# Score matmuls of the neighbourhood attention: order of the two heads' products and their PSUM banks

A Trainium2 kernel in Tile, reviewed for correctness before it was run.

## The reference

~~~python
import jax
import jax.numpy as jnp
from jax import lax
import numpy as np
D_MODEL = 2048
BATCH = 1
SEQ = 512
DEPTH = 1
GRID_W = 64
CTX_LEN = 256
EPS = 1e-6
NEG_INF = -1e30
CONV_CH = D_MODEL // 4
CONV_K = 31
NA_HEADS = 16
NA_HD = D_MODEL // 32
NA_DIM = NA_HEADS * NA_HD
NA_KH_MAX = 8
NA_KW = 16
NA_QB = 16
NA_KB = 32
HG_HEADS = 4
HG_DK = D_MODEL // 16
HG_DV = HG_DK
HG_DIM = HG_HEADS * HG_DK
HG_CHUNK = 64
MIX_DIM = CONV_CH + NA_DIM + HG_DIM
OFF_NA = 2 * CONV_CH
OFF_HG = OFF_NA + 3 * NA_DIM
IN_DIM = OFF_HG + 5 * HG_DIM
N_GROUPS = 4
EXP_PER_GROUP = 8
N_EXPERTS = N_GROUPS * EXP_PER_GROUP
TOP_K = 2
D_EXPERT = D_MODEL // 4
MOE_BLOCK = 128
kernel_name = "hybrid_conv_natten_hgrn2_hmoe_dit"
def _rmsnorm(x, g):
    xf = x.astype(jnp.float32)
    y = xf * lax.rsqrt(jnp.mean(xf * xf, axis=-1, keepdims=True) + EPS)
    return (y * g.astype(jnp.float32)).astype(x.dtype)
def _layernorm(x, g, b):
    xf = x.astype(jnp.float32)
    mu = jnp.mean(xf, axis=-1, keepdims=True)
    var = jnp.mean(jnp.square(xf - mu), axis=-1, keepdims=True)
    y = (xf - mu) * lax.rsqrt(var + EPS) * g.astype(jnp.float32) + b.astype(jnp.float32)
    return y.astype(x.dtype)
def _conv_module(u, w_dw, b_dw, ln_g, ln_b):
    a, gate = jnp.split(u, 2, axis=-1)
    h = a * jax.nn.sigmoid(gate)
    h = lax.conv_general_dilated(
        h, w_dw[:, None, :].astype(h.dtype), window_strides=(1,),
        padding=[(CONV_K // 2, CONV_K // 2)],
        dimension_numbers=("NWC", "WIO", "NWC"), feature_group_count=CONV_CH)
    h = h + b_dw.astype(h.dtype)
    return jax.nn.silu(_layernorm(h, ln_g, ln_b))
def _na_col_tables():
    nb = GRID_W // NA_QB
    qcol = np.arange(GRID_W).reshape(nb, NA_QB)
    kstart = np.clip(np.arange(nb) * NA_QB - NA_KW // 2, 0, GRID_W - NA_KB)
    kcol = kstart[:, None] + np.arange(NA_KB)[None, :]
    wstart = np.clip(qcol - NA_KW // 2, 0, GRID_W - NA_KW)
    dcol = kcol[:, None, :] - qcol[:, :, None]
    ok = (kcol[:, None, :] >= wstart[:, :, None]) & (kcol[:, None, :] < wstart[:, :, None] + NA_KW)
    dcol_idx = np.clip(dcol + NA_KW - 1, 0, 2 * NA_KW - 2)
    return kcol, dcol_idx, ok
def _na_latent(q, k, v, kc, vc, rpb):
    B, T, H, hd = q.shape
    rows = T // GRID_W
    kh = min(NA_KH_MAX, rows)
    nb = GRID_W // NA_QB
    kcol, dcol_idx, ok = _na_col_tables()
    scale = hd ** -0.5
    col_bias = jnp.where(ok, rpb.astype(jnp.float32)[:, :, dcol_idx], NEG_INF)
    qg = jnp.moveaxis(q.reshape(B, rows, nb, NA_QB, H, hd), 1, 0)
    kg = k.reshape(B, rows, GRID_W, H, hd)
    vg = v.reshape(B, rows, GRID_W, H, hd)
    def row_block(args):
        r, q_r = args
        sr = jnp.clip(r - kh // 2, 0, rows - kh)
        k_b = lax.dynamic_slice_in_dim(kg, sr, kh, axis=1)[:, :, kcol]
        v_b = lax.dynamic_slice_in_dim(vg, sr, kh, axis=1)[:, :, kcol]
        drow = sr + jnp.arange(kh) - r
        bias = jnp.take(col_bias, drow + NA_KH_MAX - 1, axis=1).transpose(0, 2, 3, 1, 4)
        s_win = jnp.einsum("bjqhd,brjkhd->bhjqrk", q_r, k_b).astype(jnp.float32) * scale + bias[None]
        s_ctx = jnp.einsum("bjqhd,bchd->bhjqc", q_r, kc).astype(jnp.float32) * scale
        s = jnp.concatenate([s_win.reshape(B, H, nb, NA_QB, kh * NA_KB), s_ctx], axis=-1)
        p = jax.nn.softmax(s, axis=-1).astype(v.dtype)
        p_win = p[..., : kh * NA_KB].reshape(B, H, nb, NA_QB, kh, NA_KB)
        p_ctx = p[..., kh * NA_KB:]
        return (jnp.einsum("bhjqrk,brjkhd->bjqhd", p_win, v_b)
                + jnp.einsum("bhjqc,bchd->bjqhd", p_ctx, vc))
    o = lax.map(row_block, (jnp.arange(rows), qg))
    return jnp.moveaxis(o, 0, 1).reshape(B, T, H * hd)
def _ctx_attn(q, k, v):
    B, L, H, hd = q.shape
    s = jnp.einsum("bqhd,bkhd->bhqk", q, k).astype(jnp.float32) * hd ** -0.5
    p = jax.nn.softmax(s, axis=-1).astype(v.dtype)
    return jnp.einsum("bhqk,bkhd->bqhd", p, v).reshape(B, L, H * hd)
def _heads(a):
    B, T, _ = a.shape
    return a.astype(jnp.float32).reshape(B, T, HG_HEADS, -1).transpose(0, 2, 1, 3)
def _hgrn_gates(z, lb):
    logf = jnp.logaddexp(jnp.log(lb), jnp.log1p(-lb) + jax.nn.log_sigmoid(z))
    return logf, -jnp.expm1(logf)
def _hgrn_scan(q, k, v, logf, s0):
    B, H, T, DK = q.shape
    DV = v.shape[-1]
    n = T // HG_CHUNK
    def chunks(a):
        return a.reshape(B, H, n, HG_CHUNK, a.shape[-1]).transpose(2, 0, 1, 3, 4)
    tri = jnp.tril(jnp.ones((HG_CHUNK, HG_CHUNK), dtype=bool))[:, :, None]
    def step(S, inp):
        qc, kc, vc, lf = inp
        b = jnp.cumsum(lf, axis=2)
        diff = b[:, :, :, None, :] - b[:, :, None, :, :]
        decay = jnp.exp(jnp.where(tri, diff, -jnp.inf))
        att = jnp.einsum("bhtk,bhsk,bhtsk->bhts", qc, kc, decay)
        o = (jnp.einsum("bhts,bhsv->bhtv", att, vc)
             + jnp.einsum("bhtk,bhkv->bhtv", qc * jnp.exp(b), S))
        b_last = b[:, :, -1, :]
        S = (jnp.exp(b_last)[..., None] * S
             + jnp.einsum("bhsk,bhsv->bhkv", kc * jnp.exp(b_last[:, :, None, :] - b), vc))
        return S, o
    S, o = lax.scan(step, s0, (chunks(q), chunks(k), chunks(v), chunks(logf)))
    return o.transpose(1, 2, 0, 3, 4).reshape(B, H, T, DV), S
def _hgrn_readout(o, g, norm_g):
    B, H, T, DV = o.shape
    o = o * lax.rsqrt(jnp.mean(o * o, axis=-1, keepdims=True) + EPS)
    o = o.transpose(0, 2, 1, 3).reshape(B, T, H * DV) * norm_g.astype(jnp.float32)
    return (o * jax.nn.silu(g.astype(jnp.float32))).astype(g.dtype)
def _hgrn_branch(ul, uc, lb, norm_g, with_ctx):
    def prep(u):
        q, i, zf, zb, g = jnp.split(u, 5, axis=-1)
        return jax.nn.silu(_heads(q)), _heads(i), _heads(zf), _heads(zb), g
    ql, il, zfl, zbl, gl = prep(ul)
    qc, ic, zfc, zbc, gc = prep(uc)
    lb = lb.astype(jnp.float32)
    lb_f = lb[0].reshape(HG_HEADS, 1, HG_DK)
    lb_b = lb[1].reshape(HG_HEADS, 1, HG_DK)
    s0 = jnp.zeros((ul.shape[0], HG_HEADS, HG_DK, HG_DV), jnp.float32)
    def flip(a):
        return a[:, :, ::-1]
    lf, kf = _hgrn_gates(zfc, lb_f)
    oc_f, sc_f = _hgrn_scan(qc, kf, ic, lf, s0)
    lf, kf = _hgrn_gates(zfl, lb_f)
    ol_f, _ = _hgrn_scan(ql, kf, il, lf, sc_f)
    lbk, kb = _hgrn_gates(flip(zbc), lb_b)
    oc_b, sc_b = _hgrn_scan(flip(qc), kb, flip(ic), lbk, s0)
    lbk, kb = _hgrn_gates(flip(zbl), lb_b)
    ol_b, _ = _hgrn_scan(flip(ql), kb, flip(il), lbk, sc_b)
    out_l = _hgrn_readout(ol_f + flip(ol_b), gl, norm_g)
    out_c = _hgrn_readout(oc_f + flip(oc_b), gc, norm_g) if with_ctx else None
    return out_l, out_c
def _hier_moe(h, w_rg, b_rg, w_re, b_re, w1, w3, w2):
    N, D = h.shape
    pg = jax.nn.softmax((h @ w_rg).astype(jnp.float32) + b_rg.astype(jnp.float32), axis=-1)
    p_grp, grp = lax.top_k(pg, 1)
    le = ((h @ w_re).astype(jnp.float32) + b_re.astype(jnp.float32)).reshape(N, N_GROUPS, EXP_PER_GROUP)
    le = jnp.take_along_axis(le, grp[:, :, None], axis=1)[:, 0]
    p_exp, idx = lax.top_k(jax.nn.softmax(le, axis=-1), TOP_K)
    p_exp = p_exp / jnp.sum(p_exp, axis=-1, keepdims=True)
    eid = (grp * EXP_PER_GROUP + idx).reshape(-1).astype(jnp.int32)
    wt = (p_grp * p_exp).reshape(-1)
    A = N * TOP_K
    tok = jnp.arange(A, dtype=jnp.int32) // TOP_K
    nblk = -(-A // MOE_BLOCK) + N_EXPERTS
    P = nblk * MOE_BLOCK
    cnt = jax.ops.segment_sum(jnp.ones((A,), jnp.int32), eid, num_segments=N_EXPERTS)
    pcnt = (cnt + MOE_BLOCK - 1) // MOE_BLOCK * MOE_BLOCK
    pend = jnp.cumsum(pcnt)
    pstart = pend - pcnt
    start = jnp.cumsum(cnt) - cnt
    order = jnp.argsort(eid)
    se = eid[order]
    dst = pstart[se] + (jnp.arange(A, dtype=jnp.int32) - start[se])
    slot_tok = jnp.full((P,), N, jnp.int32).at[dst].set(tok[order])
    slot_w = jnp.zeros((P,), jnp.float32).at[dst].set(wt[order])
    blk_e = jnp.minimum(jnp.searchsorted(pend, jnp.arange(nblk, dtype=jnp.int32) * MOE_BLOCK, side="right"),
                        N_EXPERTS - 1)
    hpad = jnp.concatenate([h, jnp.zeros((1, D), h.dtype)], axis=0)
    xs = hpad[slot_tok].reshape(nblk, MOE_BLOCK, D)
    def expert_block(args):
        e, xb = args
        return (jax.nn.silu(xb @ w1[e]) * (xb @ w3[e])) @ w2[e]
    ys = lax.map(expert_block, (blk_e, xs)).reshape(P, D)
    ys = ys * slot_w.astype(ys.dtype)[:, None]
    return jax.ops.segment_sum(ys, slot_tok, num_segments=N + 1)[:N]
def setup_inputs(seed: int = 0) -> dict:
    key = jax.random.key(seed)
    ks = jax.random.split(key, 26)
    f32 = jnp.float32
    D = D_MODEL
    inv = D ** -0.5
    def nrm(k, shape, s):
        return jax.random.normal(k, shape, f32) * s
    return {
        "x": nrm(ks[0], (BATCH, SEQ, D), 1.0),
        "c": nrm(ks[1], (BATCH, D), 1.0),
        "ctx": nrm(ks[2], (BATCH, CTX_LEN, D), 1.0),
        "c_ctx": nrm(ks[3], (D,), 1.0),
        "w_ada": nrm(ks[4], (DEPTH, D, 6 * D), 0.5 * inv),
        "b_ada": nrm(ks[5], (DEPTH, 6 * D), 0.02),
        "g_mix": 1.0 + nrm(ks[6], (DEPTH, D), 0.02),
        "g_ffn": 1.0 + nrm(ks[7], (DEPTH, D), 0.02),
        "w_in": nrm(ks[8], (DEPTH, D, IN_DIM), inv),
        "conv_w": nrm(ks[9], (DEPTH, CONV_K, CONV_CH), CONV_K ** -0.5),
        "conv_b": nrm(ks[10], (DEPTH, CONV_CH), 0.02),
        "conv_ln_g": 1.0 + nrm(ks[11], (DEPTH, CONV_CH), 0.02),
        "conv_ln_b": nrm(ks[12], (DEPTH, CONV_CH), 0.02),
        "na_rpb": nrm(ks[13], (DEPTH, NA_HEADS, 2 * NA_KH_MAX - 1, 2 * NA_KW - 1), 0.1),
        "hgrn_lb": nrm(ks[14], (DEPTH, 2, HG_DIM), 0.5),
        "hgrn_norm_g": 1.0 + nrm(ks[15], (DEPTH, HG_DIM), 0.02),
        "w_out": nrm(ks[16], (DEPTH, MIX_DIM, D), MIX_DIM ** -0.5),
        "w_router_group": nrm(ks[17], (DEPTH, D, N_GROUPS), inv),
        "b_router_group": nrm(ks[18], (DEPTH, N_GROUPS), 0.01),
        "w_router_expert": nrm(ks[19], (DEPTH, D, N_EXPERTS), inv),
        "b_router_expert": nrm(ks[20], (DEPTH, N_EXPERTS), 0.01),
        "w_exp_gate": nrm(ks[21], (DEPTH, N_EXPERTS, D, D_EXPERT), inv),
        "w_exp_up": nrm(ks[22], (DEPTH, N_EXPERTS, D, D_EXPERT), inv),
        "w_exp_down": nrm(ks[23], (DEPTH, N_EXPERTS, D_EXPERT, D), D_EXPERT ** -0.5),
        "g_final": 1.0 + nrm(ks[24], (D,), 0.02),
    }
def reference(x, c, ctx, c_ctx, w_ada, b_ada, g_mix, g_ffn, w_in, conv_w, conv_b, conv_ln_g,
              conv_ln_b, na_rpb, hgrn_lb, hgrn_norm_g, w_out, w_router_group, b_router_group,
              w_router_expert, b_router_expert, w_exp_gate, w_exp_up, w_exp_down, g_final):
    B, T, D = x.shape
    L = ctx.shape[1]
    lbs = jnp.cumsum(jax.nn.softmax(hgrn_lb.astype(jnp.float32), axis=0), axis=0)
    lbs = lbs - lbs[:1]
    sc_lat = jax.nn.silu(c)
    sc_ctx = jax.nn.silu(c_ctx)
    xl, xc = x, ctx
    for l in range(DEPTH):
        with_ctx = l < DEPTH - 1
        mod_l = (sc_lat @ w_ada[l] + b_ada[l])[:, None, :]
        mod_c = (sc_ctx @ w_ada[l] + b_ada[l])[None, None, :]
        sh1_l, s1_l, ga1_l, sh2_l, s2_l, ga2_l = jnp.split(mod_l, 6, axis=-1)
        sh1_c, s1_c, ga1_c, sh2_c, s2_c, ga2_c = jnp.split(mod_c, 6, axis=-1)
        hl = _rmsnorm(xl, g_mix[l]) * (1.0 + s1_l) + sh1_l
        hc = _rmsnorm(xc, g_mix[l]) * (1.0 + s1_c) + sh1_c
        ul = hl @ w_in[l]
        uc = hc @ w_in[l]
        conv_l = _conv_module(ul[..., :OFF_NA], conv_w[l], conv_b[l], conv_ln_g[l], conv_ln_b[l])
        qa, ka, va = [a.reshape(B, T, NA_HEADS, NA_HD) for a in jnp.split(ul[..., OFF_NA:OFF_HG], 3, axis=-1)]
        qcx, kcx, vcx = [a.reshape(B, L, NA_HEADS, NA_HD) for a in jnp.split(uc[..., OFF_NA:OFF_HG], 3, axis=-1)]
        na_l = _na_latent(qa, ka, va, kcx, vcx, na_rpb[l])
        hg_l, hg_c = _hgrn_branch(ul[..., OFF_HG:], uc[..., OFF_HG:], lbs[l], hgrn_norm_g[l], with_ctx)
        xl = xl + ga1_l * (jnp.concatenate([conv_l, na_l, hg_l], axis=-1) @ w_out[l])
        if with_ctx:
            conv_c = _conv_module(uc[..., :OFF_NA], conv_w[l], conv_b[l], conv_ln_g[l], conv_ln_b[l])
            na_c = _ctx_attn(qcx, kcx, vcx)
            xc = xc + ga1_c * (jnp.concatenate([conv_c, na_c, hg_c], axis=-1) @ w_out[l])
        hl = (_rmsnorm(xl, g_ffn[l]) * (1.0 + s2_l) + sh2_l).reshape(B * T, D)
        if with_ctx:
            hc = (_rmsnorm(xc, g_ffn[l]) * (1.0 + s2_c) + sh2_c).reshape(B * L, D)
            tokens = jnp.concatenate([hl, hc], axis=0)
        else:
            tokens = hl
        f = _hier_moe(tokens, w_router_group[l], b_router_group[l], w_router_expert[l],
                      b_router_expert[l], w_exp_gate[l], w_exp_up[l], w_exp_down[l])
        xl = xl + ga2_l * f[: B * T].reshape(B, T, D)
        if with_ctx:
            xc = xc + ga2_c * f[B * T:].reshape(B, L, D)
    return _rmsnorm(xl, g_final)
_drawn_inputs = setup_inputs
def setup_inputs(seed=0):
    import zlib
    import numpy as np
    out = dict(_drawn_inputs(seed))
    spreads = {}
    factors = {'ctx': 2.679,
     'b_ada': 2.992,
     'g_mix': 8.0,
     'g_ffn': 4.912,
     'conv_b': 33.758,
     'conv_ln_g': 24.355,
     'conv_ln_b': 23.146,
     'na_rpb': 8.0,
     'hgrn_norm_g': 8.0,
     'b_router_group': 7.736,
     'b_router_expert': 8.0,
     'g_final': 8.318}
    for name, (base, spread) in spreads.items():
        noise = np.random.default_rng([zlib.crc32(name.encode()), seed]).standard_normal(out[name].shape)
        drawn = base * np.exp(spread * noise) if base else spread * noise
        out[name] = jnp.asarray(drawn.astype(out[name].dtype))
    for name, factor in factors.items():
        out[name] = (out[name] * factor).astype(out[name].dtype)
    return out
~~~

## The kernel before

This version passed the check below.

Parts that the change does not touch are left out, as marked.

~~~python
from collections import deque
from contextlib import ExitStack
import concourse.bass as bass
import concourse.tile as tile
from concourse import mybir
from concourse._compat import with_exitstack
F32 = mybir.dt.float32
F32R = mybir.dt.float32r
BF16 = mybir.dt.bfloat16
U8 = mybir.dt.uint8
AF = mybir.ActivationFunctionType
ALU = mybir.AluOpType
AX = mybir.AxisListType
PSUM = bass.MemoryType.PSUM
P = 128
D = 2048
KT = D // P
T = 512
L = 256
S = T + L
ROWS = 8
CK = 31
HC = 4
NHEAD = 16
NE = 32
NL = 4 + NE
CAP = 64
EPS = 1e-6
RUN = 265
NSTART = 6
LEAD = 2
SUMS = (3, 6, 9)
BUDGET, ATTN, MOST = 0.7, 1.0, 3
NW = 6
SPLITS = {0: (4,), 1: (5,), 2: (6, 7), 4: (8,), 5: (9,), 6: (10, 11), 8: (12,), 9: (13,), 10: (14,), 11: (15,)}
STEPS = (0, 3, 3, 2, 2, 1, 1, 1, 1, 1, 1, 0, 0)
FIRST = (6, 4, 4, 2)
BOTH = ("k", "v", "zf", "zb", "i")
HEAD = ("zf", "zb", "i", "hq", "g")
MIX_ORDER = [0, 1, 2, 3, 12, 13, 14, 15, 4, 5, 6, 7, 8, 9, 10, 11]
@with_exitstack
def hybrid_block_kernel(ctx: ExitStack, tc: tile.TileContext, I, out):
# ... lines 43 to 45 left out
    const = ctx.enter_context(tc.tile_pool(name="const", bufs=1))
    psum = ctx.enter_context(tc.tile_pool(name="psum", bufs=4, space=PSUM))
    def mmbank(name):
        return psum.tile([P, 512], F32, name=name, tag="mm")
    def bank(name):
        return psum.tile([P, 512], F32, name=name, tag="bg")
    s_work, s_x = (ctx.enter_context(ExitStack()) for _ in range(2))
    slab = ctx.enter_context(tc.tile_pool(name="slab", bufs=1))
    work = s_work.enter_context(tc.tile_pool(name="work", bufs=1))
    xpool = s_x.enter_context(tc.tile_pool(name="xpool", bufs=1, side="right"))
    vec = work.tile([P, I["vec"].shape[1]], F32, name="vec")
    nc.sync.dma_start(vec, I["vec"])
    cf = const.tile([P, 256], F32, name="cf")
    nc.sync.dma_start(cf, I["cf"])
    onesc = work.tile([P, P], F32, name="onesc")
# ... lines 61 to 74 left out
    sc = work.tile([P, KT, 2], F32, name="sc")
    nc.scalar.activation(sc, c_in, AF.Silu)
    mods = const.tile([P, 6, KT, 2], F32, name="mods")
    warm = const.tile([P, 1], F32, name="warm")
# ... lines 79 to 85 left out
    def t2(name, dtype=F32, shape=None):
        return work.tile(shape or [P, 512], dtype, name=name, tag="t2", bufs=27)
    def t1(name, dtype=F32, shape=None):
        return work.tile(shape or [P, 256], dtype, name=name, tag="t1", bufs=7)
    def raw(name, shape=None):
        return slab.tile(shape or [P, 512], F32, name=name, tag="raw", bufs=6)
    def small(name, w=1):
        return work.tile([P, w], F32, name=name, tag=f"s{w}", bufs=8)
    def split_tiles(n):
        return [slab.tile([P, n], F32R, name=name, tag=name, bufs=2) for name in ("wh", "wl")]
# ... lines 96 to 104 left out
    cs = work.tile([P, KT, 32], F32, name="cs", tag="bias", bufs=2)
    nc.gpsimd.memset(cs, 0.0)
    nc.vector.tensor_copy(cs[:, :, 0:2], sc)
    xs = []
    acc0 = t2("ss_acc")
# ... lines 110 to 123 left out
    def head_load():
# ... lines 125 to 128 left out
        else:
            if q in (1, 5):
                w = raw("w_ada")
            elif q in (0, 2, 4):
                w = work.tile([P, 512], F32, name="w_ada", tag="kx", bufs=4)
# ... lines 134 to 148 left out
    xh = xpool.tile([P, KT, S], F32R, name="xh")
    xl = xpool.tile([P, KT, S], F32R, name="xl")
# ... lines 151 to 157 left out
    def head_mods(k, a_s):
        pm = bank("pm")
        nc.tensor.matmul(pm[:, 0:2], a_s[:, 0:128], sel, start=True, stop=True)
        nc.tensor.matmul(pm[:, 2:4], a_s[:, 128:256], sel, start=True, stop=True)
        t = small("m2", 2)
        nc.vector.tensor_scalar(t, pm[:, 0:2], b_ada[:, 16 + k:17 + k], 1.0, op0=ALU.add, op1=ALU.add)
# ... lines 164 to 170 left out
    def product(po, h, l, mh_, ml_, first, last):
        nc.tensor.matmul(po, h, mh_, start=first, stop=False)
        nc.tensor.matmul(po, h, ml_, start=False, stop=False)
        nc.tensor.matmul(po, l, mh_, start=False, stop=last)
    ps0 = {}
    prods, wst = deque(), {}
# ... lines 177 to 185 left out
    ss = bank("ss")
    nc.tensor.matmul(ss, ones, acc0, start=True, stop=True)
    v0, rstd = t2("v0"), acc0
    nc.vector.tensor_scalar(v0, ss, 1.0 / D, EPS, op0=ALU.mult, op1=ALU.add)
# ... lines 190 to 215 left out
    def context():
        acc = None
        for j, x_t in enumerate(xcs):
            sq = t2("sq", shape=[P, 2, L])
            nc.scalar.activation(sq, x_t, AF.Square)
# ... lines 221 to 253 left out
    cmask = work.tile([P, 3, 256], BF16, name="cmask")
    lmask = work.tile([P, 8, P], U8, name="lmask")
# ... lines 256 to 281 left out
    def rest_of_mods():
# ... lines 283 to 290 left out
        def one(j, kt):
# ... lines 292 to 294 left out
            if kt == 0:
                accs[j] = t2("m_acc")
                nc.vector.tensor_scalar(accs[j], loads.popleft(), sc[:, kt, 0:1], None, op0=ALU.mult)
            else:
                nc.vector.scalar_tensor_tensor(accs[j], loads.popleft(), sc[:, kt, 0:1], accs[j],
                                               op0=ALU.mult, op1=ALU.add)
        def total(j):
            a = accs.pop(j)
            sums = bank("sums")
            for i in range(4):
                nc.tensor.matmul(sums[32 * i:32 * i + 32, 0:128], ones[:, 0:32], a[:, cc(i)], start=True, stop=True,
                                 tile_position=(0, 32 * i))
            rows = t1("rows", shape=[P, 128])
            nc.scalar.copy(rows, sums[:, 0:128])
            yield
            pm = bank("pm")
            nc.tensor.matmul(pm[:, 0:4], rows, strips, start=True, stop=True)
            yield
            which, k0 = j // 4, 4 * (j % 4)
# ... lines 314 to 345 left out
    def conv_norm(calm):
# ... lines 347 to 351 left out
        mu = bank("mu")
        nc.tensor.matmul(mu, onesc, tot, start=True, stop=True)
        yield
        sqs = []
# ... lines 356 to 364 left out
        var = bank("var")
        nc.tensor.matmul(var, onesc, sqs[0], start=True, stop=True)
        yield
        v, r = t2("rs_v"), t2("rs_r")
# ... lines 369 to 413 left out
    def hgrn(h, z, vals, q, g):
# ... lines 415 to 419 left out
        A = t2("A")
# ... lines 421 to 445 left out
        def products(b, keys, queries, other=0):
            for c in range(4):
                for j in range(2):
                    s_, t_ = 128 * c + 64 * j, 128 * c + 64 * (j ^ other)
                    nc.tensor.matmul(b[64 * j:64 * j + 64, t_:t_ + 64], keys[:, s_:s_ + 64], queries[:, t_:t_ + 64],
                                     start=True, stop=True, tile_position=(0, 64 * j))
        def quarter(t, j, i):
            return t[64 * j:64 * j + 64, :, 64 * i:64 * i + 64]
# ... lines 454 to 460 left out
                if l == 0:
                    nc.vector.tensor_tensor(to, new, mk, op=ALU.mult)
                else:
                    nc.vector.copy_predicated(to, mk, new)
        def level_mm(l):
            b = lv[l] = bank("lv")
            products(b, *X.pop(l), l == 6)
        def level_take(l):
            take(lv.pop(l), l)
        b0, b1 = bank("vt0"), bank("vt1")
        for c in range(4):
            nc.tensor.transpose(b0[:, cc(c)], iv[:, cc(c)], ident)
        for c in range(2):
            nc.tensor.transpose(b1[:, cc(c)], ivc[:, cc(c)], ident)
        yield level(0)
        v, vc = t2("vtok"), t1("vtokc")
        nc.scalar.copy(v, b0)
        nc.scalar.copy(vc, b1[:, 0:L])
        level_mm(0)
        yield level(1)
        for l in range(1, 7):
            level_take(l - 1)
            level_mm(l)
            if l < 6:
                yield level(l + 1)
            else:
                kh = [t2("kh0"), t2("kh1")]
                qp = [t2("qp0"), t2("qp1")]
                for d in range(2):
                    nc.gpsimd.tensor_tensor(kh[d], ks[d], st[d], op=ALU.mult)
                    nc.vector.tensor_mul(qp[d], q, pp[d])
                nc.gpsimd.tensor_tensor(ks[0], ks[0], ks[1], op=ALU.add)
                yield
        level_take(6)
        order = ((0, 1, 2, 3), (3, 2, 1, 0))
        bt = [bank("kt0"), bank("kt1"), bank("ktc")]
        ktl = [t2("ktl0"), t2("ktl1"), t2("ktlc")]
        for d in range(2):
            for c in order[d][:3]:
                nc.tensor.transpose(bt[d][:, cc(c)], kh[d][:, cc(c)], ident)
            for c in range(2):
                nc.tensor.transpose(bt[2][:, cc(2 * d + c)], z[d][2][:, cc(c)], ident)
        yield
        nc.scalar.copy(ktl[0][:, 0:384], bt[0][:, 0:384])
        nc.vector.tensor_copy(ktl[1][:, 128:512], bt[1][:, 128:512])
        nc.scalar.copy(ktl[2], bt[2])
        pd = bank("pdiag")
        products(pd, ks[0], q)
        yield
        take(pd, 7)
        ps = bank("ps")
        for d in range(2):
            for c in range(2):
                nc.tensor.matmul(ps[:, cc(d)], ktl[2][:, cc(2 * d + c)], vc[:, cc(c)], start=c == 0, stop=c == 1)
        S_ = []
        for d in range(2):
            S_.append(work.tile([P, P], F32, name="S0", tag="st", bufs=4))
            nc.vector.tensor_copy(S_[d], ps[:, cc(d)])
        yield
        o = bank("o")
        for n in range(4):
            if n < 3:
                ps = bank("ps")
                for d in range(2):
                    c = order[d][n]
                    nc.tensor.matmul(ps[:, cc(d)], ktl[d][:, cc(c)], v[:, cc(c)], start=True, stop=True)
            for d in range(2):
                c = order[d][n]
                nc.tensor.matmul(o[:, cc(c)], S_[d], qp[d][:, cc(c)], start=n == 0 and d == 0, stop=False)
            if n < 3:
                for d in range(2):
                    c = order[d][n]
                    s1 = work.tile([P, P], F32, name="S1", tag="st", bufs=4)
                    i = 128 * c + end(d, 128)
                    nc.vector.scalar_tensor_tensor(s1, S_[d], pp[d][:, i:i + 1], ps[:, cc(d)], op0=ALU.mult, op1=ALU.add)
                    S_[d] = s1
                yield
        for c in range(4):
            nc.tensor.matmul(o[:, cc(c)], v[:, cc(c)], A[:, cc(c)], start=False, stop=c == 3)
        yield
        sq = t2("osq")
        nc.scalar.activation(sq, o, AF.Square)
        yield
        ms = bank("ms")
        nc.tensor.matmul(ms, ones, sq, start=True, stop=True)
        yield
        vs, rs = t2("rs_v"), t2("rs_r")
        nc.vector.tensor_scalar(vs, ms, 1.0 / P, EPS, op0=ALU.mult, op1=ALU.add)
        nc.scalar.activation(rs, vs, AF.Ln)
        yield
        nc.scalar.activation(rs, rs, AF.Exp, scale=-0.5)
        yield
        rsqrt_newton(rs, vs, rs)
        nc.vector.scalar_tensor_tensor(rs, o, hg_g[:, h:h + 1], rs, op0=ALU.mult, op1=ALU.mult)
        mix[12 + h] = t2(f"mix{12 + h}")
        nc.gpsimd.tensor_tensor(mix[12 + h], rs, g, op=ALU.mult)
        yield
    def by_unit(t):
        return t.rearrange("p (r u c) -> p u r c", r=ROWS, c=8)
    def units(t):
        return t.rearrange("p (u r c) -> p u r c", r=ROWS, c=8)
    def bias_of(h):
        run_ = t1("run", shape=[P, RUN])
        src = I["rpb"]
        for uu in range(2):
            nc.sync.dma_start(run_[64 * uu:64 * uu + 64],
                              bass.AP(tensor=src.tensor, offset=src.offset + h * src.shape[1] + 8 * uu,
                                      ap=[[31, 8], [1, 8], [1, RUN]]))
        B = work.tile([P, 4, 256], F32, name="bias", tag="bias", bufs=2)
        nc.gpsimd.memset(B[:, 3], 0.0)
        for v in range(3):
            rv = bass.AP(tensor=run_.tensor, offset=run_.offset + 248 + 8 * v,
                         ap=[list(run_.ap[0]), [-8, 4], [-31, 8], [-1, 8]])
            nc.gpsimd.tensor_tensor(units(B[:, v]), rv, units(cmask[:, v]), op=ALU.add)
        return B
    def pair_of(t, first, second, n=256):
        return bass.AP(tensor=t.tensor, offset=t.offset + first, ap=[list(t.ap[0]), [second - first, 2], [1, n]])
    HALF = (slice(0, 64), slice(64, 128))
    def keys_in(ps):
        kx = [work.tile([P, S], F32R, name="kx", tag="kx", bufs=4) for _ in range(2)]
        kl, klc = t2("kl", F32R), t1("klc", F32R)
        for h, hs in enumerate(HALF):
            nc.scalar.copy(units(kx[h][hs, 0:T]), by_unit(ps[0][hs]))
            nc.scalar.copy(kx[h][hs, T:S], ps[1][hs, 0:L])
            nc.vector.tensor_tensor(units(kl[hs]), by_unit(ps[0][hs]), units(kx[h][hs, 0:T].bitcast(F32)), op=ALU.subtract)
            nc.vector.tensor_tensor(klc[hs], ps[1][hs, 0:L], kx[h][hs, T:S].bitcast(F32), op=ALU.subtract)
        for h, hs in enumerate(HALF):
            nc.gpsimd.dma_start(kx[h][HALF[1 - h], 0:T], kl[hs])
            nc.gpsimd.dma_start(kx[h][HALF[1 - h], T:S], klc[hs])
        return kx
    def values_in(ps):
        t, c = t2("vT"), t1("vC")
        nc.scalar.copy(units(t), by_unit(ps[0]))
        nc.scalar.copy(c, ps[1][:, 0:L])
        return t, c
    def queries_in(ps):
        qx = [t2(f"qx{h}", F32R) for h in range(2)]
        ql = t2("ql", F32R)
        for h, hs in enumerate(HALF):
            nc.scalar.copy(units(qx[h][hs]), by_unit(ps[0][hs]))
            nc.gpsimd.dma_start(qx[h][HALF[1 - h]], qx[h][hs])
            nc.vector.tensor_tensor(units(ql[hs]), by_unit(ps[0][hs]), units(qx[h][hs].bitcast(F32)), op=ALU.subtract)
        return qx, ql
    def attention(p, kx, vv, qq):
        vT, vC = vv
        b = [bank(f"vt{i}") for i in range(3)]
        srcs = [vT[:, 64 * u:64 * u + 128] for u in range(7)] + [vC[:, 0:128], vC[:, 128:256]]
        for i, s_ in enumerate(srcs):
            nc.tensor.transpose(b[i // 4][:, cc(i % 4)], s_, ident)
        bias = [bias_of(2 * p + h) for h in range(2)]
        yield
        va_, vb_, vx = t2("va"), t2("vb"), t1("vx", shape=[P, 128])
        nc.vector.tensor_copy(va_, b[0])
        nc.scalar.copy(vb_, b[1])
        nc.vector.tensor_copy(vx, b[2][:, 0:128])
        vtile = [(va_, vb_, vx)[i // 4][:, cc(i % 4)] for i in range(9)]
        while "q" not in qq:
            yield
        yield
        qx, ql = qq["q"]
        o = None
        U0 = (0, 1, 3, 4)
        sS, sums, ptS = {}, {}, {}
        for n in range(7):
            j = n - 3
            if j >= 0:
                if o is None:
                    o = bank("o")
                for t in range(4):
                    vt = vtile[U0[j] + 2 * t] if t < 2 else vtile[5 + t]
                    for h, hs in enumerate(HALF):
                        nc.tensor.matmul(o[hs, cc(j)], vt[:, hs], ptS[j, h][:, cc(t)], start=t == 0, stop=t == 3,
                                         tile_position=(0, 64 * h))
            j = n - 1
            if 0 <= j < 4:
                for h in range(2):
                    rs = small("rs")
                    nc.vector.reciprocal(rs, sums[j, h])
                    nc.scalar.mul(sS[j, h], sS[j, h], rs)
            if n < 4:
                for h, hs in enumerate(HALF):
                    s_ps = bank("sc")
                    u = 64 * U0[n]
                    nc.tensor.matmul(s_ps, qx[h][:, cc(n)], pair_of(kx[h], u, T), start=True, stop=False)
                    nc.tensor.matmul(s_ps, ql[hs, cc(n)], pair_of(kx[h][hs], u, T), start=False, stop=True)
                    s_ = sS[n, h] = t2("s")
                    nm, sm = small("nm"), small("sm")
                    v = (0, 1, 1, 2)[n]
                    nc.vector.tensor_tensor_reduce(s_.rearrange("p (a b) -> p a b", a=2),
                                                   s_ps.rearrange("p (a b) -> p a b", a=2),
                                                   pair_of(bias[h], 256 * v, 768), -1.0, 3.0e38,
                                                   op0=ALU.add, op1=ALU.min, accum_out=nm)
                    nc.scalar.activation(s_, s_, AF.Exp, bias=nm, scale=-1.0, accum_out=sm)
                    sums[n, h] = sm
            j = n - 2
            if 0 <= j < 4:
                for h in range(2):
                    pt = bank("pt")
                    for t in range(4):
                        nc.tensor.transpose(pt[:, cc(t)], sS[j, h][:, cc(t)], ident)
                    x = ptS[j, h] = t2("pts")
                    if h:
                        nc.scalar.copy(x, pt)
                    else:
                        nc.vector.tensor_copy(x, pt)
            yield ATTN
        mix[4 + p] = t2(f"mix{4 + p}")
        nc.vector.tensor_copy(by_unit(mix[4 + p]), units(o))
        yield
    order = unit_order()
    jobs = deque()
    got = {}
    count = {"conv": 0, "h": 0, "p": 0}
    def finish(n, ps):
        if n == "a":
            got["a"] = ps[0]
        elif n == "gate":
            conv_in(count["conv"], got["a"], ps[0])
            count["conv"] += 1
        elif n in ("zf", "zb"):
            got[n] = gate_in(int(n == "zb"), *ps)
        elif n == "i":
            got[n] = copy_in(ps)
        elif n in ("hq", "g"):
            got[n] = silu_in(ps[0], n)
        elif n == "k":
            got[n] = keys_in(ps)
        elif n == "v":
            got["qq"] = {}
            stages.append(attention(count["p"], got["k"], values_in(ps), got["qq"]))
            count["p"] += 1
        elif n == "q":
            got["qq"]["q"] = queries_in(ps)
        if all(m in got for m in HEAD):
            zf, zb, i, q, g = (got.pop(m) for m in HEAD)
            stages.append(hgrn(count["h"], (zf, zb), i, q, g))
            count["h"] += 1
    ticks = deque()
    def add_tick(load, mm, scale=None):
        ticks.append((load, mm, scale))
    state = {}
    def in_unit(u):
        n = order[u][0]
        both = n in BOTH
        for q in range(KT // 4):
            def load(w, q=q):
                nc.sync.dma_start(w, I["w_in"][u - NSTART, :, 4 * q:4 * q + 4])
            def mm(wh, wl, q=q):
                if q == 0:
                    state["ps"] = (mmbank("p0"), mmbank("p1") if both else None)
                p0, p1 = state["ps"]
                for i in range(4):
                    kt = 4 * q + i
                    product(p0, wh[:, cc(i)], wl[:, cc(i)], xh[:, kt, 0:T], xl[:, kt, 0:T], kt == 0, kt == KT - 1)
                    if both:
                        product(p1[:, 0:L], wh[:, cc(i)], wl[:, cc(i)], xh[:, kt, T:S], xl[:, kt, T:S],
                                kt == 0, kt == KT - 1)
                if q == KT // 4 - 1:
                    ps = state["ps"]
                    jobs.append(lambda: finish(n, ps))
            add_tick(load, mm, 0.125 if n == "q" else None)
    for u in range(NSTART, 52):
        in_unit(u)
    n_in = len(ticks)
    mh, ml, halves = {}, {}, {}
    ob, pl = {}, {}
    TWO = (slice(0, NL), slice(64, 64 + NL))
    waiting = deque()
    def out_tile(dt, po):
        xt = ob["xt"].pop(dt)
        if dt == KT - 1:
            nc.scalar.copy(ob["logs"][0][TWO[0]], pl["log"][TWO[0]])
        nc.vector.scalar_tensor_tensor(xt, po, ga1[:, dt:dt + 1], xt, op0=ALU.mult, op1=ALU.add)
        yield
        if dt == 0:
            pl["log"] = bank("plog")
        pt = bank("xtr")
        for t in range(4):
            nc.tensor.transpose(pt[:, cc(t)], xt[:, cc(t)], ident)
        waiting.append((dt, xt))
        while waiting and (dt % 2 or dt == KT - 2):
            k, x_ = waiting.popleft()
            sl = TWO[k % 2]
            nc.tensor.matmul(pl["log"][sl], ob["wrs"][:, k], x_, start=k < 2, stop=k >= KT - 2,
                             tile_position=(0, sl.start))
        if dt == KT - 1:
            rows = pt.rearrange("p (t d) -> p t d", t=4)
            sqs = [ob["pool"].tile([P, P], F32, name="sq", tag="sq", bufs=4) for _ in range(4)]
            for t in (0, 1):
                nc.scalar.activation(sqs[t], pt[:, cc(t)], AF.Square, accum_out=ob["ssq"][:, t, dt:dt + 1])
            nc.vector.tensor_copy(xr[:, 2:4, cc(dt)], rows[:, 2:4])
            for t in (2, 3):
                x_ = xr[:, t, cc(dt)]
                nc.vector.tensor_tensor_reduce(sqs[t], x_, x_, 1.0, 0.0, op0=ALU.mult, op1=ALU.add,
                                               accum_out=ob["ssq"][:, t, dt:dt + 1])
            nc.scalar.copy(ob["logs"][0][TWO[1]], pl["log"][TWO[1]])
            nc.scalar.copy(xr[:, 0:2, cc(dt)], rows[:, 0:2])
            return
        nc.scalar.copy(xr[:, :, cc(dt)], pt.rearrange("p (t d) -> p t d", t=4))
        for t in range(4):
            sq = ob["pool"].tile([P, P], F32, name="sq", tag="sq", bufs=4)
            nc.scalar.activation(sq, xr[:, t, cc(dt)], AF.Square, accum_out=ob["ssq"][:, t, dt:dt + 1])
            if t == 1:
                yield
        yield
    banks = {}
    for dts in [range(4)] + [range(dt, dt + 1) for dt in range(4, KT - 4)] + [range(KT - 4, KT)]:
        for q in range(4):
            for dt in dts:
                def load(w, dt=dt, q=q):
                    nc.sync.dma_start(w, I["w_out"][dt, :, 4 * q:4 * q + 4])
                def mm(wh, wl, dt=dt, q=q):
                    if q == 0:
                        banks[dt] = mmbank("po")
                    po = banks[dt]
                    for i in range(4):
                        m = MIX_ORDER[4 * q + i]
                        product(po, wh[:, cc(i)], wl[:, cc(i)], mh[m], ml[m], q == 0 and i == 0, q == 3 and i == 3)
                    if q == 3:
                        jobs.append(lambda: stages.append(out_tile(dt, po)))
                add_tick(load, mm)
    loaded, parts = deque(), deque()
    pending = deque()
    def refill(n):
        while len(loaded) < n and pending:
            w = raw("w")
            pending.popleft()(w)
            loaded.append(w)
    def tick(beside):
        refill(3)
        if not parts:
            parts.append(split(loaded.popleft(), scale=ticks[0][2]))
            refill(3)
        load, mm, _ = ticks.popleft()
        if loaded:
            nxt = loaded.popleft()
            later = lambda: parts.append(split(nxt, scale=ticks[0][2]))
        else:
            later = lambda: None
        wh, wl = parts.popleft()
        later()
        n = len(jobs)
        mm(wh, wl)
        beside(n)
    for l, _, _ in ticks:
        pending.append(l)
    refill(3)
    parts.append(split(loaded.popleft()))
    xcs = []
    for k in range(0, KT, 2):
        xcs.append(t2(f"xc{k}", shape=[P, 2, L]))
        nc.sync.dma_start(xcs[-1], I["cT"][:, k:k + 2])
    for u in range(NSTART):
        finish(order[u][0], (ps0[u], None))
    rest_of_mods()
    normed, calm = [None], [False]
    ctx_steps = context()
    def beside_in(i, n):
        run(jobs, n)
        cost, rest = step(1)
        cost += next(ctx_steps, 0.0)
        spare = (3.9 if order[NSTART + i // 4][0] in BOTH else 2.6) - 0.6 - cost
        ops = max(0, int(spare / BUDGET))
        m = min(ops, (2 if i % 2 == 0 else 1) if taps else MOST)
        run(mod_ops, m)
# ... lines 826 to 836 left out
    xres = ctx.enter_context(tc.tile_pool(name="xres", bufs=1, side="right"))
    xr = xres.tile([P, 4, D], F32, name="xr", tag="x")
    mixs = ctx.enter_context(tc.tile_pool(name="mixs", bufs=1, side="right"))
    ga1, B2, A2, ga2 = (mods[:, i, :, 0] for i in (2, 3, 4, 5))
    def four(which, name, dtype=F32):
        return mixs.tile([P, 4, 512], dtype, name=name, tag=f"m{which}")
# ... lines 843 to 850 left out
    def open_out():
        s_work.close()
        kp = ob["keep"] = ctx.enter_context(tc.tile_pool(name="keep", bufs=1))
        iota = ob["iota"] = kp.tile([P, 516], F32, name="iota")
        nc.sync.dma_start(iota, I["iota"])
        ob["ga2b"] = kp.tile([P, D], F32, name="ga2b")
        ob["g_fin"] = kp.tile([P, KT], F32, name="g_fin")
        nc.sync.dma_start(ob["g_fin"], I["g_fin"])
        ob["s_w"] = ctx.enter_context(ExitStack())
        ob["wpool"] = ob["s_w"].enter_context(tc.tile_pool(name="wpool", bufs=NW))
        ob["s_ob"] = ctx.enter_context(ExitStack())
        p = ob["pool"] = ob["s_ob"].enter_context(tc.tile_pool(name="ob", bufs=1))
        ob["tri"] = p.tile([P, 2, P], BF16, name="tri")
        nc.gpsimd.memset(ob["tri"][:, 1], 1.0)
        ob["ssq"] = p.tile([P, 4, KT], F32, name="ssq")
        cl = ob["cl"] = p.tile([P, NL], F32, name="cl")
        ob["xt"] = {}
        wr = p.tile([P, KT, NL], F32, name="wr")
        nc.sync.dma_start(wr, I["w_r"])
        tri = p.tile([P, P], F32, name="tri32")
        nc.sync.dma_start(tri, I["tri"])
        nc.gpsimd.tensor_copy(ob["tri"][:, 0], tri)
        ob["rev"] = p.tile([P, NL], F32, name="rev")
        nc.sync.dma_start(ob["rev"], I["rev"])
        br = p.tile([P, NL], F32, name="br")
        nc.sync.dma_start(br, I["b_r"].to_broadcast([P, NL]))
        wrs = ob["wrs"] = p.tile([P, KT, NL], F32, name="wrs")
        nc.gpsimd.tensor_tensor(wrs, wr, A2[:, :, None].to_broadcast([P, KT, NL]), op=ALU.mult)
        nc.gpsimd.tensor_tensor(wr, wr, B2[:, :, None].to_broadcast([P, KT, NL]), op=ALU.mult)
        def constant():
            ws = p.tile([P, NL], F32, name="ws")
            nc.vector.tensor_reduce(ws, wr.rearrange("p k n -> p n k"), axis=AX.X, op=ALU.add)
            yield
            pcn = bank("pcn")
            nc.tensor.matmul(pcn[:, 0:NL], ones, ws, start=True, stop=True)
            nc.vector.tensor_tensor(cl, pcn[:, 0:NL], br, op=ALU.add)
            yield
        ob["constant"] = constant()
    def load_xt(dt):
        xt = ob["xt"][dt] = ob["pool"].tile([P, T], F32, name="xt", tag="xt", bufs=6)
# ... lines 891 to 916 left out
    def load_weights(n=1000):
        while places and wseq and n:
            n -= 1
            at = places.popleft()
            if at not in until or total - len(wseq) < until[at]:
                nk, c, v = wseq.popleft()
                if at == "w":
                    w = ob["wpool"].tile([P, 4, 512], F32, name="w", tag="w")
                elif at == "m":
                    w = moe.tile([P, 4, 512], F32, name="wm", tag="wm")
# ... lines 927 to 939 left out
    def beside_out(i, n):
# ... lines 941 to 949 left out
        else:
# ... lines 951 to 963 left out
            if i == n_out - 2:
                table(AF.Sqrt)
                logs = ob["pool"].tile([P, T], F32, name="logs", tag="xt", bufs=6)
                adder = ob["pool"].tile([P, NL], F32, name="adder")
# ... lines 968 to 979 left out
    def tiny(name, shape, dtype=F32, pool=None):
        return (pool or rt).tile([P] + shape, dtype, name=name)
# ... lines 982 to 987 left out
    def token_parts(n, engine=nc.vector):
# ... lines 989 to 994 left out
        else:
            h, l = (slab.tile([P, 512], F32R, name="part", tag="raw", bufs=6) for _ in range(2))
# ... lines 997 to 1003 left out
    rst = keep.tile([P, 4], F32, name="rst")
# ... lines 1005 to 1010 left out
    def gate_rows(a, b):
        if a:
            nc.scalar.copy(ga2_[:, a:b], ga2[:, a:b])
        for k in range(a, b):
            nc.tensor.matmul(held[k // 4][:, cc(k % 4)], (ga2_ if a else ga2)[:, k:k + 1].to_broadcast([P, P]), ident,
                             start=True, stop=True)
    gate_rows(0, 4)
    ob["parts"] = None
# ... lines 1019 to 1065 left out
    pp = bank("pp")
    nc.tensor.matmul(pp[:, 0:4 * NE], ob["tri"][:, 0], take.rearrange("p t e -> p (t e)"), start=True, stop=False)
    for b in range(3):
        nc.tensor.matmul(pp[:, NE * (b + 1):4 * NE].rearrange("p (t e) -> p t e", e=NE), ob["tri"][:, 1],
                         take[:, b:b + 1].to_broadcast([P, 3 - b, NE]), start=False, stop=b == 2)
    place = keep.tile([P, 4, NE], F32, name="place")
    nc.vector.scalar_tensor_tensor(place, pp[:, 0:4 * NE].rearrange("p (t e) -> p t e", t=4), 1.0, take,
                                   op0=ALU.add, op1=ALU.mult)
    aux = keep.tile([P, 4, 1 + NE], F32, name="aux")
# ... lines 1075 to 1087 left out
    moe = s_moe.enter_context(tc.tile_pool(name="moe", bufs=1))
# ... lines 1089 to 1093 left out
    def gather(g):
        oh = moe.tile([P, 4, 4, CAP], F32R, name="oh", tag="oh", bufs=1)
# ... lines 1096 to 1098 left out
        oh = oh.rearrange("p t e s -> p t (e s)")
        hs = []
        if g == 1:
            ob["parts"] = four(0, "parts", F32R)
        parts_ = deque(first_parts if g == 0 else [token_parts(0), token_parts(1)])
        yield oh, hs
        pgs = held[2:]
        for n in range(16):
# ... lines 1107 to 1114 left out
            for i in range(4):
                for m, y in enumerate(now):
                    nc.tensor.matmul(pg[i], y[:, cc(i)], oh[:, t], start=t == 0 and m == 0 and i % 2 == 0,
                                     stop=t == 3 and m == 1 and i % 2 == 1)
            if g and n < 14:
                parts_.append(token_parts(n + 2))
            if n == 3:
# ... lines 1122 to 1125 left out
                norm = moe.tile([P, 256], F32, name="norm", tag="norm", bufs=1)
                nc.scalar.copy(norm, pr[:, 0:256])
            if t == 3:
                for i in range(4):
                    k = 4 * c + i
                    h = moe.tile([P, 256], F32, name="hg", tag="hg", bufs=16)
                    nc.vector.scalar_tensor_tensor(h, pg[i], A2[:, k:k + 1], norm, op0=ALU.mult, op1=ALU.mult)
                    nc.scalar.activation(h, h, AF.Identity, bias=B2[:, k:k + 1])
                    hs.append(h)
            yield
    xf = {}
    late = deque()
    fs = keep.tile([P, 4, 5], F32, name="fs")
# ... lines 1139 to 1145 left out
    def steps(n):
        for _ in range(n):
            next(coming)
    def combine(oht, c, o, n, hl, last=False, ts=range(4)):
        x = xf.get(c)
        if x is None:
            x = xr[:, :, 512 * c:512 * c + 512]
            xf[c] = four(1 + c, "xf")
        for t in ts:
            pc = bank("pc")
            for m, y in enumerate(hl):
                nc.tensor.matmul(pc[:, 0:n], oht[:, cc(t)], y[:, 0:n], start=m == 0, stop=m == 1)
            x_ = xf[c][:, t, o:o + n]
# ... lines 1159 to 1161 left out
    def expert_pair(e, oh, hs):
# ... lines 1163 to 1166 left out
        for name in ("w1", "w3"):
            acc = prod()
            for c in range(4):
                if name == "w1" and e == 0:
                    steps(FIRST[c])
                for k in range(4 * c, 4 * c + 4):
                    if k % 2 == 0:
                        w = next_w()
                    for j in range(2):
                        nc.tensor.matmul(acc[64 * j:64 * j + 64], hs[k][:, sl + 64 * j:sl + 64 * j + 64], w[:, j, k % 2],
                                         start=k == 0, stop=k == KT - 1, tile_position=(0, 64 * j))
                while late:
# ... lines 1179 to 1184 left out
            if name == "w1":
# ... lines 1186 to 1193 left out
                tw = moe.tile([P, 2], F32, name="tw", tag="tw", bufs=2)
# ... lines 1195 to 1199 left out
                oht = slab.tile([P, T], F32R, name="oht", tag="raw", bufs=6)
# ... lines 1201 to 1207 left out
        at = slab.tile([P, 512], F32, name="at", tag="raw", bufs=6)
# ... lines 1209 to 1234 left out
        for c, o, n in ((0, 0, 512), (1, 0, 512), (2, 0, 512), (3, 0, 256), (3, 256, 256)):
# ... lines 1236 to 1241 left out
            before((1, 2, 3))
            before = lambda ts, a=(c, o, n, (wh, wl)): combine(oht, *a, True, ts)
            if c == 0:
                gain(2, 4)
# ... lines 1246 to 1248 left out
    def gain(a, b):
        for k in range(4 * a, 4 * b):
            nc.tensor.matmul(gf[k // 4][:, cc(k % 4)], ob["g_fin"][:, k:k + 1].to_broadcast([P, P]), ident, start=True, stop=True)
    coming = gather(0)
    slots = next(coming)
    any_i = keep.tile([1, 1], mybir.dt.int32, name="any_i")
    def overflow():
        far = raw("far", [P, 4, NE])
        nc.vector.tensor_scalar(far, place, float(CAP), None, op0=ALU.is_gt)
        any_p = keep.tile([P, 1], F32, name="any_p")
# ... lines 1259 to 1262 left out
        any_f = keep.tile([1, 1], F32, name="any_f")
# ... lines 1264 to 1278 left out
    fin = keep.tile([P, 4, 4], F32, name="fin")
# ... lines 1280 to 1287 left out
    ov = s_ov.enter_context(tc.tile_pool(name="ov", bufs=1))
    def big(shape, name):
        return ov.tile([P] + shape, F32, name=name, tag="big", bufs=2)
    with tc.If(flag > 0):
        far = ov.tile([P, 4, NE], F32, name="far")
        nc.vector.tensor_scalar(far, place, float(CAP), None, op0=ALU.is_gt)
        nc.vector.tensor_tensor(far, far, aux[:, :, 1:], op=ALU.mult)
        hT = ov.tile([P, KT, T], F32, name="hT")
# ... lines 1296 to 1302 left out
        ce = ov.tile([P, 1], F32, name="ce")
        nc.vector.memset(ce, 0.0)
        with tc.For_i(0, NE, 1) as e:
            here_ = ov.tile([P, NE], F32, name="here")
            nc.vector.tensor_scalar(here_, iota[:, 0:NE], ce, None, op0=ALU.is_equal)
            nc.vector.tensor_scalar(ce, ce, 1.0, None, op0=ALU.add)
            pick = ov.tile([P, 4, NE], F32, name="pick")
            nc.vector.tensor_tensor(pick, far, here_[:, None, :].to_broadcast([P, 4, NE]), op=ALU.mult)
            we = ov.tile([P, 4], F32, name="we")
            nc.vector.tensor_reduce(we, pick, axis=AX.X, op=ALU.add)
            acts = [raw(f"oa{t}") for t in range(4)]
            for f in range(4):
# ... lines 1315 to 1319 left out
                for t in range(4):
                    pb = bank("og")
                    for n, w in enumerate(ws):
                        for k in range(KT):
                            nc.tensor.matmul(pb[:, cc(n)], hT[:, k, cc(t)], w[:, k], start=k == 0, stop=k == KT - 1)
# ... lines 1325 to 1351 left out
    last = ctx.enter_context(tc.tile_pool(name="last", bufs=4))
    for t in range(4):
        o_ = last.tile([P, D], F32, name="o", tag="o")
# ... lines 1355 to 1360 left out
def constants():
# ... lines 1362 to 1369 left out
    cm = np.zeros((P, 3, 256), np.float32)
    for v, j in enumerate((0, 1, 3)):
        qcol = 16 * j + qc
        kcol = min(max(16 * j - 8, 0), 32) + kc
# ... lines 1374 to 1386 left out
    rev = np.tile(np.concatenate([np.arange(4, 0, -1), np.tile(np.arange(8, 0, -1), 4)]), (P, 1)).astype(np.float32)
# ... lines 1388 to 1427 left out
_INS = ["x", "c", "ctx", "c_ctx", "w_ada", "b_ada", "g_mix", "g_ffn", "w_in", "conv_w", "conv_b", "conv_ln_g",
        "conv_ln_b", "na_rpb", "hgrn_lb", "hgrn_norm_g", "w_out", "w_router_group", "b_router_group",
        "w_router_expert", "b_router_expert", "w_exp_gate", "w_exp_up", "w_exp_down", "g_final"]
_OUTS = [((1, T, D), "float32")]
def kernel(**inputs):
# ... lines 1433 to 1436 left out
    from concourse.bass_utils import run_bass_kernel_spmd as _run
    nc = _bacc.Bacc("TRN2", target_bir_lowering=False, num_devices=1)
    arrays = layout({n: _np.asarray(inputs[n]) for n in _INS})
    arrays.update(constants())
    aps = {n: nc.dram_tensor(n, a.shape, _mybir.dt.from_np(a.dtype), kind="ExternalInput").ap()
           for n, a in arrays.items()}
    shape, dtype = _OUTS[0]
    o = nc.dram_tensor("out_0_dram", shape, _mybir.dt.from_np(_np.dtype(dtype)), kind="ExternalOutput").ap()
# ... lines 1445 to 1449 left out
~~~

## The change

For each query block, the attention stage forms two heads' scores from a full-height product (query high part against key high and low parts) and a 64-row correction (query low part against key high part). The new version takes both heads' score banks first, issues the two full-height matmuls, and then issues the two corrections back to back. The corrections sit on partitions 0–63 and 64–127, so they use disjoint row groups of the array and can overlap. The bias, minimum and exponential steps then run head by head as before.

~~~diff
--- before.py
+++ after.py
@@ -637,13 +637,15 @@
                     rs = small("rs")
                     nc.vector.reciprocal(rs, sums[j, h])
                     nc.scalar.mul(sS[j, h], sS[j, h], rs)
             if n < 4:
+                u = 64 * U0[n]
+                scs = [bank("sc") for _ in HALF]
+                for h in range(2):
+                    nc.tensor.matmul(scs[h], qx[h][:, cc(n)], pair_of(kx[h], u, T), start=True, stop=False)
                 for h, hs in enumerate(HALF):
-                    s_ps = bank("sc")
-                    u = 64 * U0[n]
-                    nc.tensor.matmul(s_ps, qx[h][:, cc(n)], pair_of(kx[h], u, T), start=True, stop=False)
-                    nc.tensor.matmul(s_ps, ql[hs, cc(n)], pair_of(kx[h][hs], u, T), start=False, stop=True)
+                    nc.tensor.matmul(scs[h], ql[hs, cc(n)], pair_of(kx[h][hs], u, T), start=False, stop=True)
+                for h, s_ps in enumerate(scs):
                     s_ = sS[n, h] = t2("s")
                     nm, sm = small("nm"), small("sm")
                     v = (0, 1, 1, 2)[n]
                     nc.vector.tensor_tensor_reduce(s_.rearrange("p (a b) -> p a b", a=2),
~~~

## The check

The check is the build for the chip, then a run in the instruction-level simulator with its race detector on. The run must end, and the outputs must be finite and agree with the reference within bounds. The ways it can end:

A. it passes
B. a data race: two accesses to the same memory (SBUF, PSUM or DRAM) that nothing orders, a PSUM bank conflict among them
C. a semaphore race: a wait that different increments can meet, or an increment or clear that is not ordered with a wait and can change what the wait sees
D. deadlock or hang: instructions wait on each other for ever, whether the build finds the cycle, the simulator stops, or the run times out
E. NaN or inf turns up in an output or on the way
F. wrong values: finite, but they differ from the reference by more than the check allows
G. a read of memory that was never written or still holds another tile's data, or an access out of bounds
H. the build refuses the kernel: no space, an operand or instruction that the hardware rules do not allow, or a check of the builder such as low-precision accumulation
I. the chip stops the program with an error

## The review, before the run

**PSUM slots (least trusted place).** `psum` has `bufs=4` for tag "mm" and 4 for "bg", which is all eight banks. `scs = [bank("sc") for _ in HALF]` makes both score tiles live together in program order. Other "bg" tiles can be held for long: attention `o` from n=3, `o` in `hgrn`, and `pl["log"]` through the output phase. Suppose three are held and one slot is left.
- `scs[0]` takes the slot at its first matmul, and `scs[1]` must wait.
- The release of `scs[0]` needs its second matmul and its `tensor_tensor_reduce`. Neither reads anything produced from `scs[1]`.
- A slot is taken at first write, and first writes within a tag keep code order. The `ql[hs, cc(n)]` matmul of head 0 is written after the blocked matmul of head 1, and under `tc.manual_schedule()` TensorE issues in the order written, so it may not be scheduled ahead. The reduce then does not run and the slot does not come free, unless one of the other three held tiles is released.
- The order of first writes in "bg" is sc0, sc1, pt0, pt1 both before and after.
- In "t2" it is s(h=0), s(h=1), pts, also unchanged. The width-1 small tag keeps rs, rs, nm, sm, nm, sm.
- With the same order per tag and the same data dependences, a new slot cycle is unlikely as long as a second "bg" slot can come free.

**Accumulation groups.** Two groups are now open at once, but each is a full `[P, 512]` float32 tile, which is one 2 KiB bank. The Trainium skill's PSUM page says a starting matmul clears written bits only in its own bank. The `start=True` into `scs[1]` therefore cannot clear the bits of `scs[0]`. Each bank still sees one start and then one `start=False, stop=True`, both over all 128 partitions and all 512 columns.

**Row tiles side by side.** The two corrections contract over partitions 0–63 and 64–127 and may overlap in the array. The same page forbids different row tiles from writing one bank at the same time. These write two different live tiles, hence different banks. The TensorE page describes exactly this packing. The operand slices, and the absence of an explicit `tile_position`, match the version that passed.

**PE write against the vector read.** `tensor_tensor_reduce` on `s_ps` depends on both matmuls of that bank, and Tile adds the wait. Head 0's reduce may run while head 1's correction is written, but they are in different banks.

**Python names.**
- `u = 64 * U0[n]` is hoisted, and it does not depend on h.
- The full matmul uses `qx[h]` and `kx[h]` with h from `range(2)`.
- The correction uses h and hs from `enumerate(HALF)`.
- The last loop rebinds h and `s_ps` together, so `bias[h]`, `sS[n, h]` and `sums[n, h]` match the bank.
- `hs` is stale in the last loop, but nothing there reads it. The `o[hs, cc(j)]` loop rebinds it.

**Bounds and initialisation.** `pair_of(kx[h], u, T)` covers columns u..u+255 and 512..767 of 768. U0 is at most 4, so u is at most 256 and the first run ends at 511. All of `kx`, `qx` and `ql` is written by `keys_in` and `queries_in`: in `kx` and `qx` one half by copy and the opposite half by DMA, and in `ql` both halves by subtraction. None of this changed.

**Numerics.** Each bank receives the same two addends in the same order, so scores are unchanged. The negation, minimum, exponential and row sums are untouched.

**Semaphores.** None are hand-written in the changed code; Tile generates them.

**Build rules.** Shapes, dtypes (F32R operands, float32 output) and N=512 are the same as before. Only the issue order moved.

The remaining doubt is the scheduler under heavy bank pressure, since head 0's correction cannot pass a blocked head 1.

Chances: A 93%, B 1%, C 0.5%, D 3%, E 0.3%, F 1%, G 0.5%, H 0.5%, I 0.2%.

Forecast: A

## The result

The version passed the check. It also gave the right result on a Trainium2 chip.

## Why

The change reorders the four score matmuls of a trip, takes both banks before them, and puts head 0's reduce and exponential after head 1's matmuls; no operand changes. For n = 0 to 3 the old order was full product of head 0, correction of head 0, full product of head 1, correction of head 1. The new order is full 0, full 1, correction 0, correction 1. It holds if the banks, the accumulation and the pairing of head with tile survive that move.

**Bank slots.** `psum` has `bufs=4`, and `bank` uses tag "bg". In code order both score tiles are now written before either is read. The order of first writes under "bg" is still the two scores, then the two `pt` tiles.
- If only one slot is free, `scs[0]` takes it and `scs[1]` waits for a release.
- The holder, `scs[0]`, is released after its correction and its `tensor_tensor_reduce`.
- The correction comes after head 1's full matmul in the code, but it reads only `ql[hs, cc(n)]` and `kx[0]`. Nothing it needs comes from `scs[1]`, but under `tc.manual_schedule()` TensorE issues in the order written, so it stays behind head 1's full matmul.

So the wait would close into a cycle unless another "bg" holder is released. The reduce also needs a "t2" slot for `s_`, and both score banks can be held during that wait. The order of first writes in "t2" did not change. The old version also did not tie head 1's matmuls to head 0's reduce by data. The code already keeps several "bg" banks live in one stage: `b = [bank(f"vt{i}") for i in range(3)]` is filled before any of the three is copied out. The build and the run ended, which settles that this schedule has no deadlock.

Because head 0's correction is issued after head 1's full matmul, the slot of `scs[0]` cannot come free until `scs[1]` has got another slot.

**Accumulation.** The full products carry `start=True, stop=False` and the corrections `start=False, stop=True`. In each bank the start still comes first and covers all 128 partitions and 512 columns. Each score tile is `[P, 512]` float32, one whole bank, so the second start cannot clear the written bits of the first group. Two narrower products open together in one bank with two starts, or a correction placed ahead of its own start, would have lost a partial sum without any error from the hardware.

**Neighbouring corrections.** One contracts over partitions 0–63 and the other over 64–127, so they may be in the array together. They write different live tiles, hence different banks. One shared bank would have put two row tiles on the same PSUM words.

**Matmul against the vector read.** The reduce of head h reads `s_ps`, and Tile orders it after both writes of that tile. Head 0's reduce may run beside head 1's correction, but in another bank.

**Names.** `for h, s_ps in enumerate(scs)` rebinds the head and the bank together, so `bias[h]`, `sS[n, h]` and `sums[n, h]` belong to that bank. `hs` is left over from the loop before, but the last loop does not read it. Had the last loop kept using one fixed bank, both heads would have taken the same scores. `u` depends only on n, so hoisting it is safe.

**Numbers.** Each bank receives the same two contributions in the same order as before, so nothing after the scores sees a different sum.

The evidence does not settle how many "bg" banks other stages hold when the scores are formed, since much of the stage driver is left out. Whether the two corrections really overlap, and whether the kernel became faster, is not shown. No variant with fewer banks was run.

## On a chip

A simulator pass alone leaves open how the real array overlaps the two 64-row corrections: the Trainium skill's PSUM page reports errors or silently wrong sums when different row tiles write one bank and quadrant together, and nothing shown says how the simulator models that overlap. By the code the two write different banks, and this version did give the right result on a Trainium2 chip.

## The review in hindsight

The forecast was right. The deciding step was the slot argument: "The release of `scs[0]` needs its second matmul and its `tensor_tensor_reduce`. Neither reads anything produced from `scs[1]`." Together with the unchanged order of first writes in each tag, this did not fully answer the main new risk, a deadlock over banks, since `tc.manual_schedule()` keeps head 0's correction behind head 1's full matmul. The accumulation step was sound, since it checked that each group owns a whole bank.

Another gap is real but small. The review listed the "t2" order, but did not say that both score banks can be held while head 0's reduce waits for its `s_` slot. The answer is in the code: the old version's data dependences already allowed head 1's matmuls to run before head 0's reduce, so holding both banks was not a new possibility. The example with three banks held was an assumption, which the review marked with "Suppose".

## What to carry to other kernels

When a change interleaves two accumulation groups, check that each group has its own PSUM bank, or that groups sharing a bank and quadrant use one row tile and different columns, with a start only on the first matmul issued there and a stop only on the last, and that in each bank the start still comes before the accumulating matmul. When two tiles of one tag become live together, ask whether releasing the first needs anything made from the second, or an instruction that `tc.manual_schedule()` keeps behind the second's first write on its engine, and whether the order of first writes in every tag is unchanged. When one loop is split into several, check that each later loop rebinds every name it reads, above all the index together with its buffer.
